# A change to a kernel

A Trainium2 kernel in raw Bass. Each change is traced through the code before it is run; then its result is given, and at the end why.

## The inputs

From the reference program:

~~~python
D_MODEL = 1024
BATCH = 1
SEQ = 512
DEPTH = 2
CHUNK = 64
N_META = 16
PAD_FRONT = 128 - N_META
Q_BLOCK = 128
NORM_EPS = 1e-6
NEG_INF = -1e30
A_HEADS = 8
A_DIM = 64
IDX_HEADS = 8
IDX_DIM = 64
IDX_SCALE = (IDX_DIM ** -0.5) * (IDX_HEADS ** -0.5)
TOPK_MAX = 256
B_HEADS = 4
B_DK = 64
B_DV = 128
GLA_GATE_RANK = 16
GLA_TAU = 16.0
C_HEADS = 4
C_DK = 64
C_DV = 128
ROPE_BASE = 10000.0
D_HEADS = 8
D_DIM = 64
REL_BUCKETS = 32
REL_MAX_DIST = 128
SPLIT_AB = (A_HEADS * A_DIM, A_HEADS * A_DIM, A_HEADS * A_DIM, A_HEADS * A_DIM,
            IDX_HEADS * IDX_DIM, IDX_DIM, IDX_HEADS,
            B_HEADS * B_DK, B_HEADS * B_DK, B_HEADS * B_DV, B_HEADS * B_DV, GLA_GATE_RANK)
SPLIT_CD = (C_HEADS * C_DK, C_HEADS * C_DK, C_HEADS * C_DV, C_HEADS * C_DV,
            D_HEADS * D_DIM, D_HEADS * D_DIM, D_HEADS * D_DIM, D_HEADS * D_DIM)
W_AB = sum(SPLIT_AB)
W_CD = sum(SPLIT_CD)
MIX_AB = A_HEADS * A_DIM + B_HEADS * B_DV
N_EVEN = (DEPTH + 1) // 2
def setup_inputs(seed=0):
    out = dict(first_inputs(seed))
    for name, value in second_inputs(seed + 1).items():
        if name != "x":
            out[name + "_2"] = value
    return out
def setup_inputs(seed=0):
    import zlib
    import numpy as np
    out = dict(_drawn_inputs(seed))
    spreads = {}
    factors = {'rel_bias': 6.849,
     'a_q_a_norm_2': 8.0,
     'a_kv_a_norm_2': 6.006,
     'a_q_head_norm_2': 8.0,
     'a_k_head_norm_2': 8.0,
     'ffn2_norm_2': 8.0,
     'a_pool_scale_2': 7.666}
    for name, (base, spread) in spreads.items():
        noise = np.random.default_rng([zlib.crc32(name.encode()), seed]).standard_normal(out[name].shape)
        drawn = base * np.exp(spread * noise) if base else spread * noise
        out[name] = __import__('jax').numpy.asarray(drawn.astype(out[name].dtype))
    for name, factor in factors.items():
        out[name] = (out[name] * factor).astype(out[name].dtype)
    return out
~~~

## The kernel

This version passes the check below. Parts that the changes do not touch are left out, as marked.

~~~python
import numpy as np
import concourse.bass as bass
from concourse import mybir
from contextlib import ExitStack
F32 = mybir.dt.float32
F32R = mybir.dt.float32r
BF16 = mybir.dt.bfloat16
ALU = mybir.AluOpType
ACT = mybir.ActivationFunctionType
AX = mybir.AxisListType
P = 128
D = 1024
# ... lines 13 to 15 left out
T = SEQ + META
PAD = P - META
CH = 64
NT = SEQ // P
DFF = 2816
FT = DFF // P
BC = 256
EXP_SAFE = 30.0
EPS = 1e-6
NEG = -1e30
BIG = 3e38
TAKEN = -3e38
TOPK = 128
HEADS = 8
HD = 64
LH = 4
LV = 128
IDX_SCALE = (64 ** -0.5) * (8 ** -0.5)
MQK = 96
ROPE = 32
NFFN = 4
GROUPS = ((0, 8), (8, 8), (16, 6))
def token_tile(t):
    return (0, META) if t == 0 else (META + P * (t - 1), P)
def shape_constants():
# ... lines 41 to 47 stand in the diff
            rot[m + HD // 2, m] = -1.0
        else:
            rot[m - HD // 2, m] = 1.0
    out["rot"] = rot
    half = HD // 2
    inv = (np.float32(10000.0) ** (-np.arange(half, dtype=np.float32) / np.float32(half))).astype(np.float32)
    pos = (np.arange(T) + PAD).astype(np.float32)
    ang = (pos[None, :] * inv[p % half][:, None]).astype(np.float32)
    out["cos"], out["sin"] = np.cos(ang.astype(np.float64)), np.sin(ang.astype(np.float64))
    s, c = p[:, None], p[None, :]
    same = (s // CH == c // CH) & (c >= s)
    lg = np.log(1.0 - 2.0 ** (-5.0 - np.arange(LH)))
    out["decay"] = np.concatenate([np.where(same, np.exp(lg[h] * np.maximum(c - s, 0)), 0.0) for h in range(LH)], 1)
    out["chunk_tri"] = np.concatenate([same * 1.0] * 2, 1)
    i = np.arange(CH)
    out["xi"] = np.concatenate([np.exp(lg[2 * q + p // HD][:, None] * (i + 1)[None, :]) for q in range(2)], 1)
    out["zeta"] = np.stack([np.exp(lg[h] * (CH - 1 - p % CH)) for h in range(LH)], 1)
    out["zeta_meta"] = np.stack([np.exp(lg[h] * (META - 1 - np.minimum(p, META - 1))) for h in range(LH)], 1)
    out["chunk_decay"] = np.stack([np.exp(lg[2 * q + p // HD] * CH) for q in range(2)], 1)
    out["suffix"] = -1.0 * (s >= c)
    out["minus_one"] = -np.ones((P, P))
    out["not_before"] = np.where(s < c, 0.0, NEG)
    out["causal"] = np.concatenate([np.zeros((P, SEQ - P)), np.where(c <= s, 0.0, NEG)], 1)
    mpos = np.arange(SEQ, dtype=np.float32).reshape(NT, P)
    minv = (np.float32(10000.0) ** (-np.arange(0, ROPE, 2, dtype=np.float32) / np.float32(ROPE))).astype(np.float32)
    mang = (mpos[:, :, None] * minv).astype(np.float32).astype(np.float64)
    out["mcos"] = np.cos(mang).transpose(1, 0, 2).reshape(P, -1)
    out["msin"] = np.sin(mang).transpose(1, 0, 2).reshape(P, -1)
    cnt = np.stack([np.concatenate([w / np.minimum(np.arange(1, 17), w)]) for w in (2, 4, 8, 16)])
    out["pool_head"] = np.broadcast_to(cnt.reshape(-1), (P, 64))
    cd = ("decay", "xi", "zeta", "zeta_meta", "chunk_decay", "suffix", "not_before")
    mla = ("causal", "mcos", "msin", "pool_head")
    turn = ("rot", "cos", "sin")
    where, packs = {}, [[], [], [], []]
    for n, a in out.items():
        i = 1 if n in cd else 2 if n in mla else 3 if n in turn else 0
        where[n] = (i, sum(x.shape[1] for x in packs[i]), a.shape[1])
        packs[i].append(a)
    return where, [np.ascontiguousarray(np.concatenate(x, 1).astype(np.float32)) for x in packs]
BIAS_SPAN = T + P - 1
SBUF0 = 16512
def bucket_constants():
    rel = np.arange(BIAS_SPAN) - (T - 1)
    n = -rel
    ret = np.where(n < 0, 16, 0)
    n = np.abs(n)
# ... lines 94 to 100 stand in the diff
        ("a_q_a_norm_2", 3), ("a_kv_a_norm_2", 2), ("a_pool_scale_2", 4), ("gla_gate_b", 2), ("c_conv_w_2", 24))
ROW_AT = {}
_n = 0
for _name, _rows in ROWS:
    ROW_AT[_name] = _n
    _n += _rows
NROWS = _n
class Block:
    def __init__(self, weight, rows, cols, evac, form="F", bank=None):
        self.weight, self.rows, self.cols, self.evac, self.form, self.bank = weight, rows, cols, evac, form, bank
        self.kts = rows[1] // P
def weight_plan():
    blocks, first = [], {}
    def add(name, weight, layer, row0, nrows, col0, ncols, evac, form="F", bank=None):
        first[name] = len(blocks)
        for c in range(col0, col0 + ncols, BC):
            w = min(BC, col0 + ncols - c)
            n = (NT + (form == "T1")) if form[0] == "T" else -(-w // P) * (1 + (form == "H"))
            j = n * ((c - col0) // BC)
            blocks.append(Block((weight, layer), (row0, nrows), [(c, w, 0)], evac * n, form, bank[j:j + n] if bank else None))
    add("iq", "w_in_ab", 0, 0, D, 2048, 512, "A", "F", [0, 1, 2, 3])
    first["narrow"] = len(blocks)
    blocks.append(Block(("w_in_ab", 0), (0, D), [(2560, 64, 0), (2560, 64, 64), (4168, 16, 128), (4168, 16, 144), (2624, 8, 160)], "DD", "W", [0, 2]))
# ... lines 124 to 130 left out
    add("ag", "w_in_ab", 0, 0, D, 1536, 512, "D", "W", [5, 5, 5, 5])
# ... lines 132 to 189 left out
BLOCKS, FIRST, UNITS = weight_plan()
def units_before(b):
    return BLOCKS[b].unit0 if b < len(BLOCKS) else len(UNITS)
def evacs_before(b, engine):
    return sum(x[0] == engine for x in UNITS[:units_before(b)])
def bank_of(u):
    return UNITS[u][2]
def program(nc, inp, const_in, buckets_in, out, bias_line):
    ctx = ExitStack()
    sems = {}
    def S(name):
        if name not in sems:
            sems[name] = ctx.enter_context(nc.semaphore(name))
        return sems[name]
    ps = ctx.enter_context(nc.psum_tensor("ps", [P, 8, 512], F32))
    def at(name, off, shape, dtype=F32):
        assert off % 8 == 0
        return nc.alloc_sbuf_tensor_at(name, shape, dtype, offset=SBUF0 + 4 * off)
# ... lines 208 to 218 left out
    def const(name, c0=0, n=None, rows=P):
        pack, at_, width = CONST[name]
        return K[pack][0:rows, at_ + c0:at_ + (width if n is None else c0 + n)]
    ident = const("ident")
# ... lines 223 to 232 left out
    SCW = [META + P * (j + 1) for j in range(NT)]
    SCO = [sum(SCW[:j]) for j in range(NT)]
    score = at("score", 36208, [P, sum(SCW)])
# ... lines 236 to 261 left out
    strip = at("strip", 37608, [P, HEADS, T])
# ... lines 263 to 310 left out
    both = at("both", 29744, [P, SEQ])
# ... lines 312 to 352 left out
    mixparts = {"gla": lambda m: (MH[:, m:m + 4, :], ML[:, m:m + 4, :]), "dsa": lambda m: (MH[:, m:m + 4, :], ML[:, m:m + 4, :]),
# ... lines 354 to 361 left out
    def banks(b0, width, rows=P):
        return ps[0:rows, b0:b0 + 2, 0:width // 2]
    def halves(ap, width):
        return ap.rearrange("p (a b) -> p a b", a=2) if len(ap.shape) == 2 else ap
# ... lines 366 to 371 left out
    def load_block(sp, b):
        blk = BLOCKS[b]
        if b >= 2:
            sp.wait_ge(S("weights_low"), b - 1)
        w = inp[blk.weight[0]][blk.weight[1]]
        r0, nr = blk.rows
        for c0, n, to in blk.cols:
            src = w[r0:r0 + nr, c0:c0 + n].rearrange("(k p) c -> p k c", p=P)
            sp.dma_start(raw[:, b % 2, 0:blk.kts, to:to + n], src).then_inc(S(f"raw_ready_{b % 2}"), 16)
# ... lines 381 to 384 left out
    def split_high(act, b):
# ... lines 386 to 391 left out
        nc.scalar.activation(wh[:, b % 2, 0:k, 0:w], raw[:, b % 2, 0:k, 0:w], ACT.Copy).then_inc(S("weights_high"), 1)
# ... lines 393 to 399 left out
    def wait_slot(pe, u):
        for v in UNITS[u][3]:
            e, n = UNITS[v][0:2]
            pe.wait_ge(S("evac_act" if e == "A" else "evac_dve"), n)
# ... lines 404 to 406 left out
        bank = bank_of(blk.unit0 + i)
# ... lines 408 to 461 left out
    H_READY = {"cd": evacs_before(FIRST["out_dsa"], "D"), "ffn0": evacs_before(FIRST["out_sb"], "D"),
               "mla": evacs_before(FIRST["mla_in"], "D") - KT, "ffn1": evacs_before(FIRST["mla_out"], "D"),
               "ffn2": evacs_before(FIRST["ffn2"], "D") - KT, "conv": evacs_before(FIRST["conv_in"], "D") - KT,
               "ffn3": evacs_before(FIRST["conv_out"], "D")}
# ... lines 466 to 469 left out
    def late_act(act, name, m):
# ... lines 471 to 479 left out
        nc.scalar.activation(late_pair(name, m)[0], late_src(name, m), ACT.Copy, scale=g).then_inc(S("norm_high"), 1)
# ... lines 481 to 508 left out
    def late_sum_pe(pe, name):
        i = tiles_before[name][0]
        pe.wait_ge(S("square_added"), tiles_before[name][1] + KT)
        if name in ("ab", "cd"):
            for t in range(NT + 1):
                c0, n = token_tile(t)
                nc.tensor.matmul(ps[0:n, 4, 300 + t:301 + t], rstd[:, c0:c0 + n], const("minus_one", 0, 1), start=True, stop=True)
            for h in range(2):
                last = nc.tensor.matmul(ps[:, 4 + h, 0:T // 2], const("minus_one"), rstd[:, h * (T // 2):(h + 1) * (T // 2)], start=True, stop=True)
        else:
            if name == "ffn0":
                nc.tensor.matmul(ps[:, 5, :], const("minus_one"), both[:, :], start=True, stop=True)
            last = nc.tensor.matmul(ps[:, 4, :], const("minus_one"), rstd[:, 0:SEQ], start=True, stop=True)
        last.then_inc(S("norm_summed"), 1)
    def late_root_act(act, name):
        i = tiles_before[name][0]
        act.wait_ge(S("norm_summed"), i + 1)
        if name in ("ab", "cd"):
            nc.scalar.activation(rtok[0:META, 0:1], ps[0:META, 4, 300:301], ACT.Sqrt, scale=-1.0 / D, bias=EPS)
            nc.scalar.activation(rtok[:, 1:NT + 1], ps[:, 4, 301:301 + NT], ACT.Sqrt, scale=-1.0 / D, bias=EPS)
            ins = nc.scalar.activation(halves(rstd[:, :], T), banks(4, T), ACT.Sqrt, scale=-1.0 / D, bias=EPS)
# ... lines 530 to 557 left out
    def lat_act(act, m):
        n = tiles_before["qlat"][1] + m
        act.wait_ge(S("evac_dve"), UNITS[BLOCKS[FIRST["mla_in"]].unit0 + LAT_UNIT[m]][1])
        nc.scalar.activation(lath[:, m, :], lat_src(m), ACT.Copy, scale=lat_gain(m)).then_inc(S("norm_high"), 1)
# ... lines 562 to 576 left out
    def lat_sum_pe(pe):
        pe.wait_ge(S("square_added"), tiles_before["kvlat"][1] + 2)
        for which in range(2):
            for t in range(NT):
                last = nc.tensor.matmul(ps[:, 4, which * NT + t:which * NT + t + 1], lat_squares[:, which, t * P:(t + 1) * P], const("minus_one", 0, 1),
# ... lines 582 to 604 left out
    def tri_const(kind):
        return (lambda p_: const("chunk_tri")) if kind == "gla" else (lambda p_: const("decay", 256 * p_, 256))
# ... lines 607 to 629 left out
    def gate_act(act, tag, i, tile0, tile, off=0):
# ... lines 631 to 634 left out
        nc.scalar.activation(mixparts[tag](tile0)[0][:, :, c0:c0 + n], t4, ACT.Copy).then_inc(S(tag + "_mix_high"), 1)
    class Soft:
        def __init__(self, tag, tiles, q, k, v, width, scale, bias, off, lg, pt, weighed, factors, mx, gate, tile0, meta, banks, fill=None, between=None,
# ... lines 638 to 641 left out
            self.score_at, self.turn_at, self.meta_at, self.out_at = banks
# ... lines 643 to 669 left out
    def soft_pe(pe, A, ready):
# ... lines 671 to 702 left out
        def values(i):
# ... lines 704 to 712 left out
            kts = ([0] if A.meta else []) + list(range(1, t + 1))
# ... lines 714 to 745 left out
    def soft_dve(dve, A, ready):
# ... lines 747 to 749 left out
        def logits(i):
# ... lines 751 to 764 left out
            else:
                o, z, b = halves(A.lg[0:n, i % 2, 0:w], w), ps[0:n, s0:s0 + 2, 0:w // 2], halves(b, w)
# ... lines 767 to 825 left out
    def soft_act(act, A, ready):
# ... lines 827 to 840 left out
        def turned(i):
# ... lines 842 to 846 left out
            nc.scalar.activation(A.probs(i)[:, 0:t * P], ps[:, A.turn_at[i % len(A.turn_at)], 0:t * P], ACT.Copy).then_inc(S(tg + "_turned_out"), 1)
# ... lines 848 to 863 left out
    def ffn_act(act, f):
        late_root_act(act, f"ffn{f}")
        for b0, t0, pairs in ffn_blocks(f):
            for p_ in range(pairs):
# ... lines 868 to 872 left out
                for i in range(2):
                    act.wait_ge(S("hidden"), FT * f + t0 + 2 * p_ + i + 1)
                    nc.scalar.activation(GH[:, 2 * p_ + i, :], tmp[:, i, 0:SEQ], ACT.Copy).then_inc(S("hidden_high"), 1)
# ... lines 876 to 940 left out
    mla = Soft("mla", [1, 2, 3, 4], lambda h, c0, n: qtT[0:MQK, h, c0:c0 + n], lambda h, c0, n: ktT[0:MQK, h, c0:c0 + n],
               lambda kt, h: kvtok[:, kt - 1, h * P + HD:(h + 1) * P], lambda t: P * t, lambda t, n, h: qroot[0:n, t - 1, h:h + 1],
               lambda dve, i, t, h, n, w: const("causal", SEQ - P * t, w), META, mlg, mpt, mweighed, mfactors, mmx, None, 4, False, ((0, 1), (4, 6), None, (5, 7)),
               None, mla_between, one_bank=True, negated=True)
    def second_sp(sp):
        sp.wait_ge(S("unit_done"), units_before(FIRST["second"]))
        sp.dma_start(K[2][:, :], const_in[2]).then_inc(S("side_in"), 16)
        sp.dma_start(wpool[:, :, :], inp["a_w_pool_2"][0].rearrange("g c d -> c g d")).then_inc(S("side_in"), 16)
        for i, name in enumerate(("a_q_head_norm_2", "a_k_head_norm_2")):
            sp.dma_start(head_gain[:, i, :], inp[name][0:1, :].broadcast_to([P, MQK])).then_inc(S("side_in"), 16)
            sp.dma_start(gain_at_row[0:HD, i:i + 1], inp[name][0:1, 0:HD].rearrange("a d -> d a")).then_inc(S("side_in"), 16)
        for b in range(FIRST["second"] + 2, len(BLOCKS)):
            load_block(sp, b)
        for t in range(NT):
            sp.wait_ge(S("out_copied"), 2 * t + 2)
            sp.dma_start(out[0, t * P:(t + 1) * P, :], xo[:, t, :]).then_inc(S("out_stored"), 16)
        sp.wait_ge(S("out_stored"), 16 * NT)
# ... lines 958 to 960 left out
    def second_act(act):
# ... lines 962 to 974 left out
        nc.scalar.activation(krt[:, :, :], ps[:, 5, 0:NT * ROPE].rearrange("p (t e) -> p t e", t=NT), ACT.Copy).then_inc(S("kr_out"), 1)
        split_high(act, M_IN + 6)
        act.wait_ge(S("parts_ready"), 3)
        def up_evict(b):
            for i in range(NT):
# ... lines 980 to 985 left out
                nc.scalar.activation(dst, ps[:, bank_of(u), 0:BC], ACT.Copy, scale=r).then_inc(S("evac_act"), 1)
            split_high(act, b + 2)
        def q_square(j):
            act.wait_ge(S("evac_act"), evacs_before(P_OUT, "A"))
# ... lines 990 to 992 left out
        def heads_out(n):
            dst, which, j = (ktT, 1, n) if n < NT else (qtT, 0, n - NT)
            act.wait_ge(S("head_turned"), 2 * n + 2)
            for g in range(2):
                nc.scalar.activation(dst[0:MQK, 4 * g:4 * g + 4, j * P:(j + 1) * P], ps[0:MQK, 4 + 2 * (n % 2) + g, :].rearrange("p (h c) -> p h c", h=4),
                                     ACT.Copy, scale=gain_at_row[:, which:which + 1]).then_inc(S("head_out"), 1)
        for g in range(4):
            up_evict(KV_UP + g)
        for g in range(4):
            act.wait_ge(S("pool_scaled"), g + 1)
            nc.scalar.activation(GH[:, g, :], tmp[:, g % 2, 0:SEQ], ACT.Copy).then_inc(S("pool_high"), 1)
        up_evict(Q_UP)
        act.wait_ge(S("evac_act"), evacs_before(Q_UP, "A"))
# ... lines 1006 to 1029 left out
        nc.scalar.preload_act_table_set("natural_log_exp_and_others")
# ... lines 1031 to 1035 left out
        for q in range(4):
            for j in range(3):
                b = C_IN + 3 * q + j
                if j == 2:
                    for i in range(2):
                        act.wait_ge(S("evac_dve"), UNITS[BLOCKS[b].unit0 + i][1])
                        nc.scalar.activation(GH[:, 2 * q + i, :], tmp[:, i, 0:SEQ], ACT.Copy).then_inc(S("conv_high"), 1)
# ... lines 1043 to 1045 left out
    def rope_tables_dve(dve):
        half = ROPE // 2
        dve.wait_ge(S("side_in"), 160)
# ... lines 1049 to 1051 left out
        for which, tab in ((0, qtab), (1, ktab)):
            for x, (name, g0) in enumerate((("mcos", HD), ("msin", HD + half), ("mcos", HD + half), ("msin", HD))):
                ins = nc.vector.tensor_tensor(tab[:, x, :, :], const(name).rearrange("p (t e) -> p t e", t=NT),
# ... lines 1055 to 1095 left out
    def pool_dve(dve, g):
        dve.wait_ge(S("evac_dve"), evacs_before(Q_UP, "D") - 3 + g)
# ... lines 1098 to 1104 left out
        step(dve, nc.vector.tensor_tensor(src[:, 0:16], src[:, 0:16], const("pool_head", 16 * g, 16), ALU.mult))
# ... lines 1106 to 1117 left out
    def second_dve(dve):
# ... lines 1119 to 1154 left out
        soft_dve(dve, mla, lambda e: None)
# ... lines 1156 to 1197 left out
    def second_pe(pe):
# ... lines 1199 to 1213 left out
        pe.wait_ge(S("side_in"), 160)
# ... lines 1215 to 1239 left out
        pe.wait_ge(S("evac_act"), evacs_before(P_OUT, "A"))
# ... lines 1241 to 1255 left out
        pe.wait_ge(S("evac_dve"), evacs_before(M_OUT, "D"))
# ... lines 1257 to 1279 left out
    AV, AG = FIRST["av"], FIRST["ag"]
    av_units = [(AV + q, i) for q in range(2) for i in range(NT + 1)]
    ag = [(AG + q, i) for q in range(2) for i in range(2)]
    DSA_KSTEPS = [8, 8, 4, 4, 4, 4, 2, 2] + [1] * 24 + [1, 0] * 4
    dsa_units = ag + og
# ... lines 1285 to 1293 left out
    def dsa_evict_dve(dve, n):
# ... lines 1295 to 1298 left out
        else:
            j = 2 * (b - OG) + x
            dve.wait_ge(S("unit_done"), u + 1)
            nc.vector.tensor_tensor(halves(H[:, j, :], T), banks(bank_of(u), T), halves(H[:, j, :], T), ALU.add).then_inc(S("evac_dve"), 1)
    def dsa_evict_act(act, n):
        b, x = dsa_units[n]
        if x == 1 and b < OG:
            ab_act(act, b, 0)
            ab_act(act, b, 1)
            if b == OG - 1:
                nc.scalar.preload_act_table_set("natural_log_exp_and_others")
        elif x == 1:
            split_high(act, b + 2)
    LATE_ROUNDS = 6
    def dsa_between(eng, i):
        if eng is dve_e[0] and i <= LATE_ROUNDS:
            next(dsa.rounds, None)
        for n, end in enumerate(DSA_ENDS):
            if eng is act_e[0]:
                if end == i - 1:
                    dsa_evict_act(eng, n)
                if end == i - 2 and dsa_units[n] == (OG - 1, 1):
                    split_high(eng, OG + 1)
            elif end == i - 1:
                dsa_evict_dve(eng, n)
        if eng is dve_e[0] and i == 7:
            eng.wait_ge(S("unit_done"), BLOCKS[ag[-1][0]].unit0 + ag[-1][1] + 1)
            step(eng, nc.vector.memset(pt[:, :, 4 * P:5 * P], 0.0))
    dsa = Soft("dsa", [0, 1, 2, 3, 4],
               lambda h, c0, n: aqT[(h % 2) * HD:(h % 2) * HD + HD, h // 2, c0:c0 + n],
               lambda h, c0, n: akT[(h % 2) * HD:(h % 2) * HD + HD, h // 2, c0:c0 + n],
               lambda kt, h: av[:, kt, h * HD:(h + 1) * HD],
               lambda t: META + P * t, lambda t, n, h: -1.0, None, 0, lg, pt, weighed, factors, mx, agT, 0, True, ((0,), (2,), 3, (4, 7)),
               None, dsa_between, lambda e: e.wait_ge(S("gate_silu"), 8), negated=True)
    def units_of(name):
        b = FIRST[name]
# ... lines 1335 to 1347 stand in the diff
    halfT = T // 2
    bq, bk, aq, ak = (units_of(n) for n in ("bq", "bk", "aq", "ak"))
    GLA_KSTEPS = [14, 14, 14, 14, 12, 12, 12, 12, 12, 12]
    GLA_FILL = [[x for n, x in enumerate(aq + ak) if sum(GLA_KSTEPS[:i]) < 8 * (n + 1) <= sum(GLA_KSTEPS[:i + 1])] for i in range(len(GLA_KSTEPS))]
    def index_pe(pe, steps):
        pe.wait_ge(S("evac_act"), evacs_before(FIRST["bv"], "A"))
        pe.wait_ge(S("evac_dve"), 1)
        for n in range(NT * PAIRS):
            j, p_ = n // PAIRS, n % PAIRS
            if n:
                pe.wait_ge(S("index_relu"), 2 * n)
            w = SCW[j] // 2
            for x in range(2):
                for h in range(2):
                    r = slice(h * HD, h * HD + HD)
                    last = nc.tensor.matmul(ps[:, 4 + 2 * h + x, 0:w], iqT[r, p_, j * P:(j + 1) * P], ikT[r, x * w:(x + 1) * w], start=True, stop=True)
                    if x == 1:
                        last.then_inc(S("index_scores"), 1)
            next(steps)
            next(steps)
            if n == 0:
                pe.wait_ge(S("evac_dve"), 2)
                for j in range(NT):
# ... lines 1371 to 1375 left out
        pe.wait_ge(S("side_in"), 16)
        for p_ in range(2):
            for x in range(2):
                last = nc.tensor.matmul(ps[:, 4 + 2 * p_ + x, 0:halfT], gate_w2[:, p_ * P:(p_ + 1) * P],
                                        baw[0:16, x * halfT:(x + 1) * halfT], start=True, stop=True)
        last.then_inc(S("gate_logits"), 1)
    def index_act(act):
        act.wait_ge(S("bias_stored"), 16)
        for i in range(NT * HEADS):
# ... lines 1385 to 1388 left out
            nc.scalar.activation(halves(relu[:, i % 4, 0:w], w), ps[:, 4 + 2 * (i % 2):6 + 2 * (i % 2), 0:w // 2], ACT.Relu).then_inc(S("index_relu"), 1)
# ... lines 1390 to 1394 left out
        for p_ in range(2):
            g = gain[:, ROW_AT["gla_gate_b"] + p_:ROW_AT["gla_gate_b"] + p_ + 1]
            ins = nc.scalar.activation(halves(e1[:, p_, :], T), banks(4 + 2 * p_, T), ACT.Abs, bias=g)
        ins.then_inc(S("gate_abs"), 1)
        nc.scalar.preload_act_table_set("natural_log_exp_and_others")
# ... lines 1400 to 1409 left out
    def index_dve(dve):
# ... lines 1411 to 1415 left out
        for i in range(NT * HEADS):
            j, h = i // HEADS, i % HEADS
            sc = score[:, SCO[j]:SCO[j] + SCW[j]]
# ... lines 1419 to 1430 left out
        for p_ in range(2):
            g = gain[:, ROW_AT["gla_gate_b"] + p_:ROW_AT["gla_gate_b"] + p_ + 1]
            ins = nc.vector.tensor_scalar(halves(e2[:, p_, :], T), banks(4 + 2 * p_, T), g, 0.0, ALU.add, ALU.min)
# ... lines 1434 to 1456 left out
    def topk_steps(dve, js):
        for j in js:
            sc = score[:, SCO[j]:SCO[j] + SCW[j]]
            last64 = score[0:CH, SCO[j] + SCW[j] - CH:SCO[j] + SCW[j]]
# ... lines 1461 to 1469 left out
    def ab_name(b):
        return [n for n in ("iq", "narrow", "bq", "bk", "bv", "bg", "aq", "ak", "av", "ag") if FIRST[n] <= b][-1]
    def ab_act(act, b, i):
# ... lines 1473 to 1475 left out
        if name == "iq":
            act.wait_ge(S("unit_done"), u + 1)
            nc.scalar.activation(iqT[:, m, :], ps[:, bank_of(u), :], ACT.Copy).then_inc(S("evac_act"), 1)
        elif name in ("av", "bv"):
# ... lines 1480 to 1485 left out
            nc.scalar.activation(dst, ps[0:n, bank_of(u), 0:BC], ACT.Copy, scale=rtok[0:n, i:i + 1]).then_inc(S("evac_act"), 1)
        elif name in ("ag", "bg"):
            g = {"ag": agT, "bg": bgT}[name][:, m, :]
            act.wait_ge(S("evac_dve"), UNITS[u][1])
            nc.scalar.activation(g, g, ACT.Silu).then_inc(S("gate_silu"), 1)
        if i == len(BLOCKS[b].evac) - 1 and b != OG - 1:
            split_high(act, b + 2)
    def ab_dve(dve, b, i):
        name = ab_name(b)
        u = BLOCKS[b].unit0 + i
        m = len(BLOCKS[b].evac) * (b - FIRST[name]) + i
        if UNITS[u][0] == "A":
            return
        dve.wait_ge(S("unit_done"), u + 1)
        if name == "aq":
            c = slice(m % 2 * halfT, (m % 2 + 1) * halfT)
            nc.vector.scalar_tensor_tensor(out=aqT[:, m // 2, c], in0=ps[:, bank_of(u), 0:halfT], scalar=HD ** -0.5, in1=rstd[:, c],
                                           op0=ALU.mult, op1=ALU.mult).then_inc(S("evac_dve"), 1)
            return
        if name == "ak":
            c = slice(m % 2 * halfT, (m % 2 + 1) * halfT)
            nc.vector.tensor_tensor(akT[:, m // 2, c], ps[:, bank_of(u), 0:halfT], rstd[:, c], ALU.mult).then_inc(S("evac_dve"), 1)
            return
        n = 40 if name == "narrow" and i else P
# ... lines 1510 to 1528 stand in the diff
        name = cd_name(b)
        u = BLOCKS[b].unit0 + i
        if name in ("cv", "dv0", "dv1"):
            n = token_tile(i)[1]
            act.wait_ge(S("unit_done"), u + 1)
            act.wait_ge(S("parts_ready"), 2 if name[0] in "cd" else 1)
            dst, c0 = {"cv": (cv, BC * (b - FIRST["cv"])), "dv0": (dv, 0), "dv1": (dv, BC)}[name]
            nc.scalar.activation(dst[0:n, i, c0:c0 + BC], ps[0:n, bank_of(u), 0:BC], ACT.Copy, scale=rtok[0:n, i:i + 1]).then_inc(S("evac_act"), 1)
        elif name in ("cg", "dg0", "dg1"):
            g = cgT[:, 2 * (b - FIRST["cg"]) + i, :] if name == "cg" else dgT[:, 2 * int(name[-1]) + i, :]
            act.wait_ge(S("evac_dve"), UNITS[u][1])
            nc.scalar.activation(g, g, ACT.Silu).then_inc(S("gate_silu"), 1)
        if i == len(BLOCKS[b].evac) - 1:
            split_high(act, b + 2)
    def cd_dve(dve, b, i):
        name = cd_name(b)
        u = BLOCKS[b].unit0 + i
        if name in ("cv", "dv0", "dv1"):
            return
        dve.wait_ge(S("unit_done"), u + 1)
        if name == "out_ret":
            m = 2 * (b - FIRST["out_ret"]) + i
            nc.vector.tensor_tensor(H[:, m, META:T], ps[:, bank_of(u), :], H[:, m, META:T], ALU.add).then_inc(S("evac_dve"), 1)
        elif name in ("ck", "dk"):
            dst = {"ck": ckT, "dk": dkT}[name][:, 2 * (b - FIRST[name]) + i, :]
            nc.vector.scalar_tensor_tensor(out=halves(dst, T), in0=banks(bank_of(u), T), scalar=HD ** -0.5 if name == "ck" else 1.0,
                                           in1=halves(rstd[:, :], T), op0=ALU.mult, op1=ALU.mult).then_inc(S("evac_dve"), 1)
# ... lines 1556 to 1559 left out
    C0 = FIRST["cq"]
# ... lines 1561 to 1568 left out
    def rotate_pe(pe):
        pe.wait_ge(S("evac_dve"), evacs_before(FIRST["cv"], "D"))
        for i in range(4):
            if i == 3:
                pe.wait_ge(S("rotated_read"), 2)
            if i < 2:
                last = nc.tensor.matmul(ps[:, 4 + i, :], const("rot"), cqT[:, i, :], start=True, stop=True)
            else:
                for h in range(2):
                    last = nc.tensor.matmul(ps[:, 6 - 2 * (i % 2) + h, 0:halfT], const("rot"), ckT[:, i - 2, h * halfT:(h + 1) * halfT], start=True, stop=True)
            last.then_inc(S("rotated"), 1)
    def rotate_dve(dve, i):
# ... lines 1581 to 1586 left out
        if i < 2:
            ins = nc.vector.tensor_tensor(t0, ps[:, 4 + i, :], const("sin")[:, META:T], ALU.mult)
        else:
            ins = nc.vector.tensor_tensor(halves(t0, T), banks(6 - 2 * (i % 2), T), halves(const("sin"), T), ALU.mult)
        ins.then_inc(S("rotated_read"), 1)
        dve.wait_ge(S("rotated_read"), i + 1)
        step(dve, nc.vector.tensor_tensor(tmp[:, 1, 0:w], x[:, p_, :], const("cos")[:, T - w:T], ALU.mult))
        nc.vector.tensor_tensor(x[:, p_, :], t0, tmp[:, 1, 0:w], ALU.add).then_inc(S("rotary_done"), 1)
    def decayed_dve(dve):
        dve.wait_ge(S("rotary_done"), 4)
        for p_ in range(2):
            xi = const("xi", p_ * CH, CH).rearrange("p (a i) -> p a i", a=1).broadcast_to([P, 8, CH])
# ... lines 1599 to 1618 left out
    ret = Linear("ret", cqx, cqT, ckT, ckT, kh1, cv, tri_const("ret"), lambda p_, c: const("chunk_decay", p_, 1), state1, att1, ob1, stat1, cgT,
# ... lines 1620 to 1630 left out
    def keys_act(act, L):
        for t in range(NT + 1):
            n = token_tile(t)[1]
            act.wait_ge(S(L.tag + "_keys_turned"), t + 1)
            if L.zeta:
                for h in range(LH):
                    z = const("zeta" if t else "zeta_meta", h, 1, n)
                    ins = nc.scalar.activation(L.kh[0:n, t, h * HD:(h + 1) * HD], ps[0:n, 4 + t % 4, h * HD:(h + 1) * HD], ACT.Copy, scale=z)
            else:
                ins = nc.scalar.activation(L.kh[0:n, t, :], ps[0:n, 4 + t % 4, 0:256], ACT.Copy)
# ... lines 1641 to 1759 left out
    def lin_act(act, L):
        tg = L.tag
        for i in range(L.first, NL_):
# ... lines 1763 to 1771 left out
            for h in range(2):
                hh = 2 * p_ + h
                ins = nc.scalar.activation(L.ob[0:n, t % 2, hh * P:(hh + 1) * P], ps[0:n, 3 + h, 0:P], ACT.Copy, accum_out=st[:, 0, hh:hh + 1])
# ... lines 1775 to 1796 left out
    def sb_pe(pe, steps):
        def z(f):
            p = f // 2
            for g in range(2):
# ... lines 1801 to 1806 left out
                for i, at_, w in tiles:
                    k0, kn = token_tile(i)
                    for h in range(2):
                        r = slice(h * HD, h * HD + HD)
                        rows = slice(h * HD, h * HD + META) if part == 3 else slice(0, P)
                        last = nc.tensor.matmul(ps[rows, 2 * g + h, at_:at_ + w], dkT[r, p, k0:k0 + kn], dqT[r, p, SEQ - w:SEQ],
                                                start=at_ == 0, stop=True, skip_group_check=True)
# ... lines 1814 to 1817 left out
                for h in range(2):
                    for i, at_, w in tiles:
                        last = nc.tensor.matmul(ps[:, 2 * g + h, at_:at_ + P], ident16[:, :], mask16[:, :], start=False, stop=True, skip_group_check=True)
                    last.then_inc(S("sb_z"), 1)
        def sums(f):
            for j in range(4):
# ... lines 1824 to 1835 left out
                elif part == 1:
                    pe.wait_ge(S("sb_later"), 6 * p + h + 1)
                    last = nc.tensor.matmul(o[:, 128:384], const("minus_one"), later[:, h, 640:896], start=False, stop=True, skip_group_check=True)
                else:
                    pe.wait_ge(S("sb_later"), 6 * p + 2 + h + 1)
                    last = nc.tensor.matmul(o[:, 128:512], const("minus_one"), later[:, h, 128:512], start=False, stop=True, skip_group_check=True)
# ... lines 1842 to 1846 left out
            for x in (0, 256):
                for h in range(2):
# ... lines 1849 to 1851 left out
                    nc.tensor.matmul(ps[r, 2 + h, x:x + 256], const("suffix")[r, r], soft[r, h, a + x:a + x + 256], start=False, stop=False, skip_group_check=True)
            pe.wait_ge(S("sb_later"), 6 * p + 6)
            for x in (0, 256):
                for h in range(2):
                    r = sb_rows(4 * f + 2 + h)
                    last = nc.tensor.matmul(ps[r, 2 + h, x:x + 256], const("minus_one", 0, META), later[:, h, a + x:a + x + 256], start=False, stop=True, skip_group_check=True)
# ... lines 1858 to 1870 left out
        for f in range(PHASES):
# ... lines 1872 to 1874 left out
            if f == 0:
                pe.wait_ge(S("evac_act"), UNITS[units_before(FIRST["dg0"]) - 1][1])
# ... lines 1877 to 1889 left out
    def sb_dve(dve):
# ... lines 1891 to 1926 left out
        for f in range(PHASES):
            for j in range(4):
                negative(4 * f + j)
            if f == 0:
# ... lines 1931 to 1936 left out
                nc.vector.tensor_copy(suffix_r[:, :], const("suffix"))
                ins = nc.vector.tensor_copy(minus_r[:, :], const("minus_one"))
# ... lines 1939 to 1956 left out
    def sb_act(act):
# ... lines 1958 to 1974 left out
        def high_soft(n):
# ... lines 1976 to 1978 left out
            nc.scalar.activation(soft_hi[:, h, a - P:b - P], soft_of(n), ACT.Copy).then_inc(S("sb_soft_high"), 1)
        def high(p):
            act.wait_ge(S("sb_gated"), p + 1)
            nc.scalar.activation(MHs[:, p, :], tmp[:, p % 2, 0:SEQ], ACT.Copy).then_inc(S("sb_mix_high"), 1)
        for f in range(PHASES):
            if f == 0:
                nc.scalar.preload_act_table_set("natural_log_exp_and_others")
# ... lines 1986 to 2002 left out
            if any(cd_name(b)[:2] == "dg" for b, i in sb_between(f)):
                nc.scalar.preload_act_table_set("natural_log_exp_and_others")
# ... lines 2005 to 2009 left out
    def out_tail_dve(dve, b0, wide, after):
        for m in range(KT):
            u = BLOCKS[b0].unit0 + m
            dve.wait_ge(S("unit_done"), u + 1)
            if wide:
                ins = nc.vector.tensor_tensor(halves(H[:, m, :], T), banks(bank_of(u), T), halves(H[:, m, :], T), ALU.add)
# ... lines 2016 to 2019 left out
                late_dve(dve, after, m - 1)
        late_dve(dve, after, KT - 1)
    def out_tail_act(act, b0, after):
        for q in range(KT // 2):
            late_act(act, after, 2 * q)
            split_high(act, b0 + q + 2)
            late_act(act, after, 2 * q + 1)
    block = ctx.enter_context(nc.Block())
    @block.sync
    def _(sp):
        sp.dma_start(xm[:, :], inp["meta_tokens"]).then_inc(S("const_in"), 16)
        sp.dma_start(K[0][:, :], const_in[0]).then_inc(S("const_in"), 16)
        load_block(sp, 0)
        for t in range(NT):
            sp.dma_start(xt[:, t, :], inp["x"][0, t * P:(t + 1) * P, :]).then_inc(S(f"x_in_{t}"), 16)
        load_block(sp, 1)
        sp.dma_start(onehot[:, :], buckets_in).then_inc(S("bias_in"), 16)
        sp.dma_start(rb[:, :], inp["rel_bias"]).then_inc(S("bias_in"), 16)
        sp.dma_start(gate_w2[:, :], inp["gla_gate_w2"][0]).then_inc(S("side_in"), 16)
        for b in range(2, 4):
            load_block(sp, b)
        sp.wait_ge(S("bias_rows"), 2)
# ... lines 2042 to 2051 stand in the diff
        sp.dma_start(K[3][:, :], const_in[3]).then_inc(S("side_in"), 16)
        for b in range(C0 + 2, FIRST["second"] + 2):
            load_block(sp, b)
        second_sp(sp)
    @block.gpsimd
    def _(pool):
        for b in range(OG + 1):
            split_low(pool, b)
# ... lines 2060 to 2066 stand in the diff
                pool.wait_ge(S("dsa_logits"), i - 1)
            w = dsa.width(t)
# ... lines 2069 to 2075 stand in the diff
            split_low(pool, b)
        second_pool(pool)
    @block.scalar
    def _(act):
        act_e[0] = act
        for name, n in ROWS:
            src = inp[name]
            if len(src.shape) == 3:
                src = src.rearrange("a b c -> (a b) c")
            if len(src.shape) == 2:
                src = src.rearrange("a (r c) -> (a r) c", c=P)
            else:
                src = src.rearrange("(r c) -> r c", c=P)
            act.dma_start(rows[ROW_AT[name]:ROW_AT[name] + n, :], src).then_inc(S("rows_in"), 16)
        split_high(act, 0)
        for t in range(NT):
            act.wait_ge(S("turned_in"), 2 * t + 3)
            nc.scalar.activation(H[:, 4:8, META + t * P:META + (t + 1) * P], ps[:, 4 + (2 * t + 2) % 4, :].rearrange("p (k n) -> p k n", k=4),
                                 ACT.Copy).then_inc(S("h_done_act"), 1)
        act.wait_ge(S("gain_done"), 1)
        late_act(act, "ab", 0)
        late_act(act, "ab", 1)
        split_high(act, 1)
        for m in range(2, KT):
            late_act(act, "ab", m)
        act.wait_ge(S("bias_line_ps"), 1)
        nc.scalar.activation(line[:, 0:512], ps[0:HEADS, 7, :], ACT.Copy).then_inc(S("bias_rows"), 1)
        nc.scalar.activation(line[:, 512:BIAS_SPAN], ps[0:HEADS, 6, 0:BIAS_SPAN - 512], ACT.Copy).then_inc(S("bias_rows"), 1)
        for b in range(2):
            for i in range(2):
                ab_act(act, b, i)
        late_root_act(act, "ab")
        ab_act(act, FIRST["narrow"], 0)
        ab_act(act, FIRST["narrow"], 1)
        index_act(act)
        for b in range(FIRST["bv"], FIRST["aq"]):
            if b == FIRST["bv"] + 1:
                keys_act(act, gla)
            for i in range(3 if b == FIRST["bv"] else 0, len(BLOCKS[b].evac)):
                ab_act(act, b, i)
        lin_act(act, gla)
        for b, i in av_units[:NT + 1]:
            ab_act(act, b, i)
# ... lines 2119 to 2125 stand in the diff
        for b in range(C0, FIRST["dq0"]):
            if b == FIRST["cg"]:
                keys_act(act, ret)
            for i in range(len(BLOCKS[b].evac)):
                cd_act(act, b, i)
        lin_act(act, ret)
        sb_act(act)
        out_tail_act(act, C_OUT, "ffn0")
        second_act(act)
    @block.vector
    def _(dve):
        dve_e[0] = dve
        step(dve, nc.vector.memset(reset[:, :], 1.0))
        nc.vector.memset(reset[:, 0:1], 0.0)
        step(dve, nc.vector.memset(reset[:, META:T].rearrange("p (c i) -> p c i", i=CH)[:, :, 0:1], 0.0))
        dve.wait_ge(S("turned_in"), 1)
        nc.vector.tensor_copy(H[:, :, 0:META], ps[:, 4, 0:KT * META].rearrange("p (k n) -> p k n", k=KT)).then_inc(S("h_done"), 1)
        dve.wait_ge(S("gain_turned"), 1)
        nc.vector.tensor_copy(gain[:, 0:NROWS], ps[:, 0, 0:NROWS]).then_inc(S("gain_done"), 1)
        for t in range(NT):
            dve.wait_ge(S("turned_in"), 2 * t + 2)
            nc.vector.tensor_copy(H[:, 0:4, META + t * P:META + (t + 1) * P], ps[:, 4 + (2 * t + 1) % 4, :].rearrange("p (k n) -> p k n", k=4)).then_inc(S("h_done"), 1)
        for m in range(KT):
# ... lines 2149 to 2152 left out
        late_scale_dve(dve, "ab")
        dve.wait_ge(S("parts_ready"), 1)
        ab_dve(dve, FIRST["narrow"], 0)
        ab_dve(dve, FIRST["narrow"], 1)
        index_dve(dve)
        nc.vector.memset(av[:, 0, :], 0.0).then_inc(S("av_zero"), 1)
        for n, _ in enumerate(topk_steps(dve, (0, 1))):
            if n == BG_ROUNDS[0]:
                ab_dve(dve, FIRST["bg"], 0)
            if n == BG_ROUNDS[1]:
                ab_dve(dve, FIRST["bg"], 1)
        for i in range(2):
            ab_dve(dve, FIRST["bg"] + 1, i)
        rounds = topk_steps(dve, (2, 3))
        def some_rounds(i):
            for _ in range(2):
                next(rounds)
        dve.wait_ge(S("gate_silu"), 4)
        lin_dve(dve, gla, some_rounds)
        lin_normalise(dve, gla, NT)
        lin_gate(dve, gla, NT)
        for _ in range(2 * TOPK // 8 - 2 * len(gla.ksteps) - LATE_ROUNDS):
# ... lines 2175 to 2181 stand in the diff
        nc.vector.tensor_copy(ident16[:, :], ident)
        nc.vector.tensor_copy(mask16[:, :], const("not_before")).then_inc(S("mask_in"), 1)
        for b in range(C0, FIRST["dq0"]):
            if b == FIRST["cv"] + 1:
                for i in range(4):
                    rotate_dve(dve, i)
                decayed_dve(dve)
            for i in range(len(BLOCKS[b].evac)):
                cd_dve(dve, b, i)
        lin_dve(dve, ret)
        sb_dve(dve)
        out_tail_dve(dve, C_OUT, False, "ffn0")
        second_dve(dve)
    @block.tensor
    def _(pe):
        n1, l1 = (lambda m: NH1[:, m, :]), (lambda m: NL1[:, m, :])
        nx, lx = (lambda m: NH1[:, m, META:T]), (lambda m: NL1[:, m, META:T])
        pe.wait_ge(S("const_in"), 32)
        for k in range(KT):
            last = nc.tensor.transpose(ps[:, 4, k * META:(k + 1) * META], xm[:, k * P:(k + 1) * P], ident[0:META, 0:META])
        last.then_inc(S("turned_in"), 1)
        pe.wait_ge(S("rows_in"), 16 * len(ROWS))
# ... lines 2204 to 2228 left out
                pe.wait_ge(S("h_done_act"), NT)
                nc.tensor.matmul(ps[0:HEADS, 7, :], rb[:, :], onehot[:, 0:512], start=True, stop=True)
                nc.tensor.matmul(ps[0:HEADS, 6, 0:BIAS_SPAN - 512], rb[:, :], onehot[:, 512:BIAS_SPAN], start=True, stop=True).then_inc(S("bias_line_ps"), 1)
        late_sum_pe(pe, "ab")
        gemm(pe, FIRST["narrow"], n1, l1)
        pe.wait_ge(S("bias_rows"), 2)
        pe.wait_ge(S("norm_root"), roots_before["ab"] + 1)
        index_pe(pe, unit_steps(pe, bq + bk, n1, l1))
        for b in range(FIRST["bv"], FIRST["aq"]):
            if b == FIRST["bv"] + 1:
                pe.wait_ge(S("gla_scaled"), 1)
                keys_pe(pe, gla)
            gemm(pe, b, n1, l1)
        pe.wait_ge(S("gla_scaled"), 3)
        pe.wait_ge(S("evac_act"), evacs_before(FIRST["bg"], "A"))
        pe.wait_ge(S("evac_dve"), evacs_before(FIRST["aq"], "D"))
        lin_pe(pe, gla, unit_steps(pe, aq + ak, n1, l1))
        dense = chain_of(unit_steps(pe, av_units + ag, n1, l1),
                         unit_steps(pe, og, lambda m: MH[:, 4 + m, :], lambda m: ML[:, 4 + m, :]))
        for _ in range(steps_in(av_units[:NT + 1])):
            next(dense)
        lin_turn(pe, gla, NT)
# ... lines 2251 to 2258 stand in the diff
            for _ in range(DSA_KSTEPS[i]):
                next(dense)
        dsa.fill = dsa_fill
        soft_pe(pe, dsa, lambda e: None)
        gemm_halves(pe, OG + 4, lambda m: MH[:, m, :], lambda m: ML[:, m, :], lambda e, h: e.wait_ge(S("dsa_mix_low"), NT + 1 if h else 3))
        for b in range(OG + 5, OG + 8):
            gemm(pe, b, lambda m: MH[:, m, :], lambda m: ML[:, m, :])
        n1, l1 = (lambda m: NH1[:, m, :]), (lambda m: NL1[:, m, :])
        nx, lx = (lambda m: NH1[:, m, META:T]), (lambda m: NL1[:, m, META:T])
        for b in range(C0, FIRST["dq0"]):
            if b == FIRST["cv"] + 1:
                pe.wait_ge(S("side_in"), 64)
                rotate_pe(pe)
            elif b == FIRST["cg"]:
                pe.wait_ge(S("rotary_done"), 4)
                keys_pe(pe, ret)
            elif b == FIRST["dk"] + 1:
                pe.wait_ge(S("ret_keys_out"), NT + 1)
            hi, lo = (nx, lx) if BLOCKS[b].form == "F" else (n1, l1)
            gemm(pe, b, hi, lo, late_ready(pe, "cd") if b == C0 else None, "cd" if b == C0 else None)
        pe.wait_ge(S("rotary_done"), 5)
        pe.wait_ge(S("evac_act"), evacs_before(FIRST["dv0"], "A"))
        pe.wait_ge(S("evac_dve"), evacs_before(FIRST["dq0"], "D"))
# ... lines 2282 to 2292 left out
def kernel(**inputs):
# ... lines 2294 to 2297 left out
    for name in inputs:
        a = np.ascontiguousarray(inputs[name])
# ... lines 2300 to 2306 left out
    with program(nc, inp, [inp[f"const{i}"] for i in range(4)], inp["buckets"], out, bias_line):
# ... lines 2308 to 2310 left out
~~~

## The check

Each version is built for the chip and then run in the instruction-level simulator with its race detector on. The run must end, and the outputs must be finite and agree with the reference within bounds. A version can fail by a data race, a semaphore race, a deadlock, NaN or inf, wrong values, a read of memory that it has not written, or a refusal by the build. The simulator fills memory that was never written with NaN and refuses most reads of bytes that still belong to an earlier tile.

## Change 1, to the kernel above

~~~diff
--- before.py
+++ after.py
@@ -41,7 +41,6 @@
     out = {}
     p = np.arange(P)
     out["ident"] = np.eye(P)
-    out["flip"] = np.eye(P)[::-1]
     rot = np.zeros((P, P))
     for m in range(P):
         if m % HD < HD // 2:
@@ -94,7 +93,7 @@
     nf = np.maximum(n, 1).astype(np.float32)
     large = 8 + (np.log(nf / np.float32(8)) / np.float32(np.log(16.0)) * np.float32(8)).astype(np.int32)
     b = ret + np.where(n < 8, n, np.minimum(large, 15))
-    return (np.arange(32)[:, None] == b[None, :]).astype(np.float32)
+    return np.ascontiguousarray((np.arange(32)[:, None] == b[None, ::-1]).astype(np.float32))
 CONST, CONST_DATA = shape_constants()
 BUCKETS = bucket_constants()
 ROWS = (("norm_g", 16), ("final_g", 8), ("ffn1_norm_2", 16), ("mix_norm_2", 16), ("ffn2_norm_2", 16),
@@ -1335,13 +1334,16 @@
         n = {"aq": 2, "ak": 2, "av": 2, "ag": 2, "bv": 2, "bg": 2, "iq": 2}.get(name, 1)
         return [(b + q, i) for q in range(n) for i in range(len(BLOCKS[b].evac))]
     PAIRS = HEADS // 2
+    def strip_of(h, at_, n, w):
+        a = strip[0:n, h, T - 1 - at_:T - at_]
+        return bass.AP(a.tensor, a.offset, [list(a.ap[0]), [-1, w]])
     def strip_at(t):
         return T - P if t == 0 else SEQ - P * t
     def bm_of(i):
         return (bm_first if i < 3 * HEADS else bm)[:, i % 2, :]
     def dsa_bias(dve, i, t, h, n, w):
         if t == 0:
-            return strip[0:n, h, 400:400 + w]
+            return strip_of(h, 400, n, w)
         dve.wait_ge(S("bias_masked"), i - HEADS + 1)
         return bm_of(i)[0:n, 0:w]
     dsa.bias = dsa_bias
@@ -1510,19 +1512,6 @@
         dst = (baw[:, :] if i else ikT[:, :]) if name == "narrow" else {"bq": bqT, "bk": bkT, "bg": bgT, "ag": agT}[name][:, m, :]
         nc.vector.scalar_tensor_tensor(out=halves(dst, T), in0=banks(bank_of(u), T, n), scalar=HD ** -0.5 if name == "bq" else 1.0,
                                        in1=halves(rstd[0:n, :], T), op0=ALU.mult, op1=ALU.mult).then_inc(S("evac_dve"), 1)
-    def strips_pe(pe):
-        pe.wait_ge(S("side_in"), 32)
-        for h in range(HEADS):
-            if h >= 2:
-                pe.wait_ge(S("strip_out"), h - 1)
-            for x in range(2):
-                last = nc.tensor.matmul(ps[:, 2 + 2 * (h % 2) + x, 0:halfT], const("flip"), strip[:, h, x * halfT:(x + 1) * halfT], start=True, stop=True)
-            last.then_inc(S("strip_turned"), 1)
-    def strips_act(act):
-        nc.scalar.preload_act_table_set("natural_log_exp_and_others")
-        for h in range(HEADS):
-            act.wait_ge(S("strip_turned"), h + 1)
-            nc.scalar.activation(halves(strip[:, h, :], T), banks(2 + 2 * (h % 2), T), ACT.Copy).then_inc(S("strip_out"), 1)
     def cd_name(b):
         return [n for n in ("cq", "ck", "cv", "cg", "dk", "dq0", "dv0", "dg0", "dq1", "dv1", "dg1", "out_ret") if FIRST[n] <= b][-1]
     def cd_act(act, b, i):
@@ -2042,10 +2031,11 @@
         sp.dma_start(bias_line, line[:, :]).then_inc(S("bias_stored"), 16)
         for b in range(4, FIRST["ag"] + 1):
             load_block(sp, b)
+        load_block(sp, FIRST["ag"] + 1)
         sp.wait_ge(S("bias_stored"), 16)
         sp.wait_ge(S("gla_mix_low"), NT + 1)
         sp.dma_start(strip[:, :, :], bass.AP(bias_line.tensor, bias_line.offset, [[1, P], [BIAS_SPAN, HEADS], [1, T]])).then_inc(S("side_in"), 16)
-        for b in range(FIRST["ag"] + 1, C0 + 2):
+        for b in range(FIRST["ag"] + 2, C0 + 2):
             load_block(sp, b)
         sp.wait_ge(S("unit_done"), units_before(C0))
         sp.dma_start(K[1][:, :], const_in[1]).then_inc(S("side_in"), 16)
@@ -2060,7 +2050,7 @@
         for i in range(HEADS, 5 * HEADS):
             t, h = dsa.steps[i]
             if i == HEADS:
-                pool.wait_ge(S("strip_out"), HEADS)
+                pool.wait_ge(S("side_in"), 32)
             if h == 0:
                 pool.wait_ge(S("selected"), t)
             if i >= HEADS + 2:
@@ -2069,7 +2059,7 @@
             at_ = strip_at(t)
             if i == 3 * HEADS:
                 pool.wait_ge(S("unit_done"), units_before(OG))
-            nc.gpsimd.tensor_tensor(bm_of(i)[:, 0:w], strip[:, h, at_:at_ + w], score[:, SCO[t - 1]:SCO[t - 1] + w], ALU.add).then_inc(S("bias_masked"), 1)
+            nc.gpsimd.tensor_tensor(bm_of(i)[:, 0:w], strip_of(h, at_, P, w), score[:, SCO[t - 1]:SCO[t - 1] + w], ALU.add).then_inc(S("bias_masked"), 1)
             if i in (9, 15, 23, 31):
                 split_low(pool, OG + 1 + (9, 15, 23, 31).index(i))
         for b in range(OG + 5, FIRST["second"]):
@@ -2119,7 +2109,7 @@
         lin_high(act, gla, NT)
         for b, i in av_units[NT + 1:]:
             ab_act(act, b, i)
-        strips_act(act)
+        nc.scalar.preload_act_table_set("natural_log_exp_and_others")
         soft_act(act, dsa, lambda e: None)
         out_tail_act(act, OG + 4, "cd")
         late_root_act(act, "cd")
@@ -2175,7 +2165,7 @@
             next(rounds)
         dsa.rounds = rounds
         step(dve, nc.vector.memset(pt_first[:, :, 4 * P:5 * P], 0.0))
-        soft_dve(dve, dsa, lambda e: e.wait_ge(S("strip_out"), HEADS))
+        soft_dve(dve, dsa, lambda e: e.wait_ge(S("side_in"), 32))
         out_tail_dve(dve, OG + 4, True, "cd")
         late_scale_dve(dve, "cd")
         dve.wait_ge(S("side_in"), 64)
@@ -2251,8 +2241,7 @@
         for _ in range(steps_in(av_units[NT + 1:])):
             next(dense)
         pe.wait_ge(S("gla_gated"), NT + 1)
-        strips_pe(pe)
-        pe.wait_ge(S("strip_out"), HEADS)
+        pe.wait_ge(S("evac_act"), evacs_before(FIRST["ag"], "A"))
         def dsa_fill(i):
             if i == 6:
                 pe.wait_ge(S("gla_mix_low"), NT + 1)
~~~

### Trace

1. The diff in order.
   - Constant `flip` leaves pack 0.
   - `bucket_constants` returns the one-hot columns reversed.
   - `strip_of` is new: a step -1 view of `strip`. `dsa_bias` uses it for t = 0.
   - `strips_pe` and `strips_act` go, with PSUM banks 2 to 5 as used there and semaphores `strip_turned` and `strip_out`.
   - The load of block `ag`+1 moves ahead of the strip DMA.
   - Pool waits `side_in` 32 instead of `strip_out` 8 and reads `strip_of`.
   - Act keeps only the table preload.
   - DVE's ready wait becomes `side_in` 32.
   - PE waits `evac_act` for all A units before `ag`.

2. Pack 0. Offsets come from `where`, built in the same loop, so `minus_one` and `chunk_tri` move with the data. `const` reads `CONST[name]`. The only printed reader of `flip` was `strips_pe`, now gone. The allocation of `K` is left out; a smaller pack needs no more room.

3. Is the bias value still right? T = 528 and BIAS_SPAN = 655. The old line at y had rel = y - 527; the DMA gave strip[p,x] = line[p+x], and the flip made it line[127-p+x]. The wanted element for column c is line[127-p+at_+c]. The new line is line'[y] = line[654-y], so strip[p,x] = line[654-p-x]. Equating 654-p-x with 127-p+at_+c gives x = 527-at_-c. `strip_of` starts at T-1-at_ with step -1: exactly that. The partition term agrees too.

4. Bounds of the view.
   - t = 0: at_ 400, w 16, x from 127 down to 112.
   - t = 1: at_ 384, w 144, x from 143 to 0.
   - t = 2: at_ 256, w 272, x from 271 to 0.
   - t = 4: at_ 0, w 528, x from 527 to 0.

   None leaves the head's row of 528. The slice `strip[0:n, h, T - 1 - at_:T - at_]` is one element wide, so its offset is the start, and `a.ap[0]` keeps the row step and n partitions. The DMA fills all 128 partitions; its highest line index is 127+527 = 654, the last.

5. Are the operands legal? The partition dimension is dim 0 with the row step, and the only later dimension stays in the partition, as the Trainium skill's SBUF page demands. In `logits`, `b` for t = 0 has a 2-D shape, 16 columns of step -1. The Trainium skill's page on VectorE modes names step ±1 as ordinary. For GpSimd the Trainium skill states no bar on a negative step; the operand is fp32 in SBUF, start on a 4-byte boundary. Both engines only read.

6. Who writes `strip` before its first reads? The strip DMA alone. `side_in` on sp gets gate_w2 (16), strip (32), K[1] (48), K[3] (64). Could K[1] supply the 32 early? It is issued after `unit_done` reaches `units_before(C0)`, which needs the dsa outputs, which need DVE past its wait. Could gate_w2 and strip increments mix? A value of 32 needs both full counts. The `side_in` 16 wait in `index_pe` precedes the gla work that the strip DMA waits for, so it cannot be met by strip increments. The semaphore stays unambiguous.

7. The moved load. Block `ag`+1 waits `weights_low` >= `ag`, so `split_low` of block `av`+1 must finish. Does that depend on the strip DMA? That split needs raw `av`+1, loaded earlier in the queue, its high part, and presumably a free low slot from the second `ak` block. `ak` units run in `lin_pe(gla)`, ahead of any strip use. Pool's program is `split_low` for b up to `OG` and then the mask loop, so nothing about the strip stands before it. Act's high split for `av`+1 comes at or before the `av` evictions. No cycle. The raw slot has the same guard, `b - 1`, as every other load.

8. Does the rest of SP stay live? `gla_mix_low` had to reach NT+1 before the strip DMA before too, and that wait is kept. Act's split of `ag`+1 inside `av_units[NT+1:]` can now proceed sooner. The next load, `ag`+2, starts the range, so no block is skipped or loaded twice.

9. Waits lost with `strips_pe`. `strip_out` 8 told PE that act had finished every `av` eviction and `lin_high(gla, NT)`. The new wait counts A evacuations before `ag`; the last comes from the final `av` unit, issued on act after `lin_high`. ScalarE is a strict FIFO. `gla_gated` NT+1 is still waited, covering the gla gate's PSUM reads. So dsa scores in banks 0 to 3 and outputs in 4 and 7 start after the `av` drains; the `ag` units have `wait_slot`.

10. Waits lost on DVE. `strip_out` also placed `lg` writes after act's gla work. Is that order gone? `logits` reads PSUM scores, hence follows a PE matmul that comes after the `evac_act` wait, and the order is carried across. The `pt_first` memset stood before the ready wait already.

11. Waits lost on pool. `bm_first` may alias earlier buffers; the allocations are left out. Pool reaches i = 8 after `split_low(OG)`, whose weights slot is last used by block `ag`; the slot wait is in left-out lines, and `ag` units run on PE after its new wait. `selected` 1 guards score, and the strip DMA itself follows `gla_mix_low` NT+1. With DVE waiting `bias_masked`, pool does not need anything DVE withholds: steps 0 to 7 use only `strip_of` directly. No printed access is left open.

12. Act. `preload_act_table_set` stays in the same place before `soft_act`, after the Copy evictions, so the table order is unchanged. `strip_turned` and `strip_out` have no waiter remaining in the printed lines.

13. Overwrite of `strip` afterwards: pool's reads are ordered to DVE by `bias_masked`, and those to the dsa products; K[1] and later data follow `unit_done`. In words, strip covers 37608 to 41832 and score ends at 37552, so they are disjoint.

14. Weighing: index algebra, counts and queue order all close. The riskiest new access is pool's reversed read of `strip` without the act round trip; `pool.wait_ge(S("side_in"), 32)` closes it. What remains is left-out aliasing of `bm_first` and builder treatment of a negative step. The forecast is that the version passes.

Verdict before the run: it passes the check (chance of passing: 84 in 100).

### Result

The version passed the check. It also gave the right result on a Trainium2 chip.

## Why change 1 passed

A near version failed with a data race:

~~~text
PsumBankConflict: PSUM bank conflict (core 0): PE WRITE(ps) and the earlier Activation READ(ps) both use PSUM bank 0, partitions 0-31, and nothing orders them: the earlier instruction is Activation instruction #170 and engine PE is only synchronized with Activation instructions through #169.
Prior Instruction I-2110 : ACT Activation wait:S[parts_ready]>=1 out=[dt.float32@av_66_set+768:[[2560, 128], [1, 256]]] in=[dt.float32@ps_set:[[4096, 128], [1, 256]], 0, dt.float32@rtok_57_set+1:[[5, 128], [1, 1]], 0] func=ActivationFunctionType.Copy  update:S[evac_act]++1
[cut]
~~~

From that version to this one:

~~~diff
--- before.py
+++ after.py
@@ -2242,4 +2242,5 @@
             next(dense)
         pe.wait_ge(S("gla_gated"), NT + 1)
+        pe.wait_ge(S("evac_act"), evacs_before(FIRST["ag"], "A"))
         def dsa_fill(i):
             if i == 6:
~~~

The place most easily broken is PE's entry into the dsa phase. In the parent kernel `pe.wait_ge(S("strip_out"), HEADS)` also proved that Act had drained its `av` evictions, because ScalarE is strict FIFO and `strips_act` followed them. With that round trip gone, `pe.wait_ge(S("evac_act"), evacs_before(FIRST["ag"], "A"))` carries the order.

The near version lacks exactly this line. Its message names a PE write of `ps` bank 0, partitions 0-31, against Act instruction #170. That read has output `av_66_set+768`, which is 512 + 256, and scale `rtok_57_set+1`: unit i = 1 of the second `av` block, 256 columns. It increments `evac_act`, but PE was synchronized only through #169. The dsa scores use banks 0 and 1, so a score matmul is the likely writer. `gla_gated` orders PE behind DVE's gating, not behind this eviction.

The new count includes every A unit before `ag`, hence this one. The rule comes from the PSUM skill page: two engines must not touch one bank and quadrant at once, since the chip raises `PSUM_COLLISION` rather than arbitrating. The passing version ran clean in the simulator and was right on the chip. The near version on a chip: not run.

The trace in hindsight. Step 9 decided it, by naming the lost `av` order and the line that restores it. Its "dsa scores in banks 0 to 3" is false: the banks given to `dsa`, `((0,), (2,), 3, (4, 7))`, put scores in banks 0 and 1; 2 is `turn_at`, 3 `meta_at`. Step 11's "pool does not need anything DVE withholds" is false: Pool runs `pool.wait_ge(S("dsa_logits"), i - 1)`, 9 at i = 10. That needs DVE's step 8, which needs `bias_masked` 1, already given at i = 8, so no cycle. Steps 2, 7 and 11 leaned on left-out lines; the pass settles the `bm_first` aliasing and the negative step. Step 14 ranked Pool's reversed read riskiest, while the near run points to PE's wait.

To carry over. When a removed PE and Act round trip also proved that earlier Act evictions had finished, check that PE's next writes to those PSUM banks wait on a count that includes the last such eviction.
